# A change to a kernel

A Trainium2 kernel in raw Bass. Each change is traced through the code before it is run; then its result is given, and at the end why.

## The inputs

From the reference program:

~~~python
D_MODEL = 1024
BATCH = 1
SEQ = 512
DEPTH = 1
DEC_BATCH = 8
DEC_SEQ = 1
PAST_LEN = 2048
PAGE_SIZE = 128
N_META = 16
GLA_HEADS = 4
GLA_DK = 64
GLA_DV = 128
GLA_LOWRANK = 16
GLA_GATE_TAU = 16.0
GLA_CHUNK = 64
SWA_HEADS = 8
SWA_KV_HEADS = 2
SWA_HEAD_DIM = 64
SWA_GROUP = SWA_HEADS // SWA_KV_HEADS
WINDOW = 128
SWA_BLOCK = 128
NUM_BUCKETS = 32
MAX_DISTANCE = 128
N_EXPERTS = 32
TOP_K = 4
D_FF = 1024
SWIGLU_ALPHA = 1.702
SWIGLU_LIMIT = 7.0
MOE_BLOCK = 128
RMS_EPS = 1e-6
GLA_QK = GLA_HEADS * GLA_DK
GLA_V = GLA_HEADS * GLA_DV
SWA_Q = SWA_HEADS * SWA_HEAD_DIM
SWA_KV = SWA_KV_HEADS * SWA_HEAD_DIM
MIX_WIDTH = GLA_V + SWA_Q
IN_SIZES = (GLA_QK, GLA_QK, GLA_V, GLA_V, GLA_LOWRANK, SWA_Q, SWA_KV, SWA_KV)
D_IN = GLA_QK * 2 + GLA_V * 2 + GLA_LOWRANK + SWA_Q + SWA_KV * 2
kernel_name = "hymba_gla_swa_sink_moe_step"
_drawn_inputs = setup_inputs
def setup_inputs(seed: int = 0) -> dict:
    key = jax.random.key(seed)
    ks = iter(jax.random.split(key, 32))
    f32 = jnp.float32
    def nrm(shape, scale=1.0):
        return jax.random.normal(next(ks), shape, f32) * scale
    def gain(shape):
        return 1.0 + nrm(shape, 0.1)
    return {
        "x_prompt": nrm((BATCH, SEQ, D_MODEL)),
        "x_sample": nrm((DEC_BATCH, DEC_SEQ, D_MODEL)),
        "state_gla": nrm((DEPTH, DEC_BATCH, GLA_HEADS, GLA_DK, GLA_DV)),
        "cache_swa_k": nrm((DEPTH, DEC_BATCH, WINDOW, SWA_KV_HEADS, SWA_HEAD_DIM)),
        "cache_swa_v": nrm((DEPTH, DEC_BATCH, WINDOW, SWA_KV_HEADS, SWA_HEAD_DIM)),
        "meta_tokens": nrm((N_META, D_MODEL)),
        "rel_bias_table": nrm((NUM_BUCKETS, SWA_HEADS), 0.5),
        "g_mix": gain((DEPTH, D_MODEL)),
        "w_in": nrm((DEPTH, D_MODEL, D_IN), D_MODEL ** -0.5),
        "w_a_up": nrm((DEPTH, GLA_LOWRANK, GLA_QK), GLA_LOWRANK ** -0.5),
        "b_a": nrm((DEPTH, GLA_QK), 0.1),
        "g_gla_out": gain((DEPTH, GLA_DV)),
        "g_swa_out": gain((DEPTH, SWA_Q)),
        "attn_sinks": nrm((DEPTH, SWA_HEADS), 0.5),
        "w_out": nrm((DEPTH, MIX_WIDTH, D_MODEL), MIX_WIDTH ** -0.5),
        "g_ffn": gain((DEPTH, D_MODEL)),
        "w_router": nrm((DEPTH, D_MODEL, N_EXPERTS), D_MODEL ** -0.5),
        "b_router": nrm((DEPTH, N_EXPERTS), 0.01),
        "w_up": nrm((DEPTH, N_EXPERTS, D_MODEL, 2 * D_FF), D_MODEL ** -0.5),
        "b_up": nrm((DEPTH, N_EXPERTS, 2 * D_FF), 0.01),
        "w_down": nrm((DEPTH, N_EXPERTS, D_FF, D_MODEL), D_FF ** -0.5),
        "b_down": nrm((DEPTH, N_EXPERTS, D_MODEL), 0.01),
        "g_final": gain((D_MODEL,)),
    }
def setup_inputs(seed=0):
    import zlib
    import numpy as np
    out = dict(_drawn_inputs(seed))
    spreads = {}
    factors = {'attn_sinks': 8.0, 'b_up': 8.0, 'b_down': 8.0}
    for name, (base, spread) in spreads.items():
        noise = np.random.default_rng([zlib.crc32(name.encode()), seed]).standard_normal(out[name].shape)
        drawn = base * np.exp(spread * noise) if base else spread * noise
        out[name] = jnp.asarray(drawn.astype(out[name].dtype))
    for name, factor in factors.items():
        out[name] = (out[name] * factor).astype(out[name].dtype)
    return out
~~~

## The kernel

This version passes the check below. Parts that the changes do not touch are left out, as marked.

~~~python
import math
from contextlib import ExitStack
import concourse.bass as bass
from concourse import mybir
F32 = mybir.dt.float32
F32R = mybir.dt.float32r
BF16 = mybir.dt.bfloat16
I32 = mybir.dt.int32
U32 = mybir.dt.uint32
ALU = mybir.AluOpType
ACT = mybir.ActivationFunctionType
AX = mybir.AxisListType.X
P = 128
D = 1024
KT = D // P
SEQ, META, NS = 512, 16, 8
SMALL = META + NS
PT = SEQ // P
NTILE = PT + 1
T = SMALL + SEQ
HALF = T // 2
TOK = SEQ + NS
GH, DK, DV, LOWRANK, CHUNK = 4, 64, 128, 16, 64
QH, KVH, HD, WIN = 8, 2, 64, 128
NE, TOPK, FF = 32, 4, 1024
# ... lines 26 to 35 left out
SUB = 64
MAXBLK = NE + TOK * TOPK // SUB
BLKS = MAXBLK + 3
EXTRA = (TOK - 1) // SUB
FAR = 65536.0
UNIT = 2048
UPU, DNU = 8, 4
UPB = UPU + DNU
# ... lines 44 to 46 left out
SLOT = [9, 11, 10, 5, 6, 0, 1, 2, 3, 4, 7, 8]
def moe_layer(nc, x_prompt, x_sample, state_gla, cache_k, cache_v, meta, bias_tab, g_mix, w_in, w_a_up, b_a,
# ... lines 49 to 51 left out
    slot_dram = nc.dram_tensor("slot_outputs", (TOK * TOPK, D), F32, kind="Internal").ap()
# ... lines 53 to 55 left out
    rows = [SMALL] + [P] * PT
    cols = [(0, SMALL)] + [(SMALL + P * i, SMALL + P * (i + 1)) for i in range(PT)]
    with ExitStack() as ctx:
        def sem(name):
            return ctx.enter_context(nc.semaphore(name))
        base = (nc.sbuf_base + 31) // 32 * 32
        room = (nc.sbuf_usable_end - base) // 32 * 32
        ctx.enter_context(nc.sbuf_tensor("arena", [P, (room - 64) // 4], F32))
        class Region:
            def __init__(self, start, end):
                self.at, self.end = start, end
            def __call__(self, name, shape, dt=F32):
                n = math.prod(shape[1:]) * (2 if dt == BF16 else 4)
                t = nc.alloc_sbuf_tensor_at(name, list(shape), dt, offset=base + self.at)
                self.at += (n + 31) // 32 * 32
                assert self.at <= self.end, (name, self.at, self.end)
                return t
        RAW0, SPL0 = 0, UPB * UNIT * 4
        WORK0 = SPL0 + 8 * UNIT * 4
        KEEP0 = WORK0 + 9 * D * 4
        END = room - 64
# ... lines 77 to 89 stand in the diff
        sel_dn = keep("sel_dn", [P, SUB], BF16)
        shifted = keep("shifted", [P, NTILE])
        slot_cols = keep("slot_cols", [P, NTILE, 8], BF16)
        found = keep("found", [P, 2])
# ... lines 94 to 100 stand in the diff
        R = Region(SPL0, SPL0 + KT * T * 4)
        x_rows = R("x_rows", [P, HF])
        xT = R("xT", [P, UPU, SUB])
        aT = R("aT", [P, DNU, 2, SUB])
        aT_last = R("aT_last", [P, DNU, 2, SUB])
        act_g = R("act_g", [P, HF])
# ... lines 107 to 114 stand in the diff
        g_final_bc = R("g_final_bc", [P, D])
        t_sq = R("t_sq", [P, D])
# ... lines 117 to 122 stand in the diff
        w_c_cols = R("w_c_cols", [P, KT, GA - GV])
        w_d_cols = R("w_d_cols", [P, KT, DIN - SV])
        w_ab_end, w_c0 = RAW0 + KT * (SV - GA + GV) * 4, RAW0 + KT * (SV - GA + GV) * 4
        x_at = R.at
        x_sb = R("x_sb", [P, NTILE, D])
        R = Region(SPL0, KEEP0)
# ... lines 129 to 131 left out
        gla0 = R.at
# ... lines 133 to 139 left out
        B = Region(gla0 + 3 * 2 * T * 4, R.at)
# ... lines 141 to 145 left out
        t_x2 = [v_gate[:, t].rearrange("p a n -> p (a n)") for t in range(NTILE)]
# ... lines 147 to 162 left out
        before = R("before", [P, P], BF16)
# ... lines 164 to 176 left out
        B = Region(SPL0, SPL0 + KT * T * 4)
# ... lines 178 to 180 left out
        B = Region(gla0, gla0 + 3 * 2 * T * 4)
        gla_state = B("gla_state", [P, 9, 2, DV])
        k_diag = Region(RAW0, RAW0 + UNIT * 4)("k_diag", [SMALL, NS, 2 * P])
        B = Region(RAW0, w_ab_end)
        w_out_sb = B("w_out_sb", [P, KT, D])
        xr = B("xr", [P, D])
        B = Region(w_c0, x_at)
# ... lines 188 to 197 left out
        B = Region(x_at + D * 4, SPL0)
# ... lines 199 to 206 left out
        assert B.at == RAW0 + 11 * UNIT * 4
        kT_s = B("kT_s", [P, NS, P])
        mix_small = nc.alloc_sbuf_tensor_at("mix_small", [P, D], F32, offset=base + RAW0 + 11 * UNIT * 4)
        q_swa = B("q_swa", [P, NS, QH])
        var_small = B("var_small", [SMALL, D // 2])
        B = Region(tables_at, SPL0 + KT * T * 4)
        one_hot = B("one_hot", [P, TOPK, NE])
        one_hot_k = B("one_hot_k", [P, TOPK, NE])
# ... lines 215 to 219 left out
        key_many = B("key_many", [P, NE])
        weight = B("weight", [P, 2])
        own_pair = B("own_pair", [NE, 2, NE])
        own_cols = B("own_cols", [NE, 2])
        blocks_ahead = B("blocks_ahead", [NE, NE])
        blk_cols = B("blk_cols", [P, 4])
        zT = nc.alloc_sbuf_tensor_at("zT", [P, 2, T], F32, offset=base + gla0 + 6 * 2 * T * 4)
        z_l = nc.alloc_sbuf_tensor_at("z_l", [P, 2, T], F32, offset=base + gla0 + 3 * 2 * T * 4)
        scan_keep = nc.alloc_sbuf_tensor_at("scan_keep", [P, T], F32, offset=base + gla0 + 4 * 2 * T * 4)
        ps = ctx.enter_context(nc.psum_tensor("ps", [P, 8, 512], F32))
        ld_x = [sem(f"ld_x{t}") for t in range(NTILE)]
        ld_win = [sem(f"ld_win_{c}") for c in "abcd"]
        ld_tables, ld_gmix, ld_small, ld_biases = sem("ld_tables"), sem("ld_gmix"), sem("ld_small"), sem("ld_biases")
# ... lines 233 to 235 left out
        vec_psum, vec_ready, w_a_cleared = sem("vec_psum"), sem("vec_ready"), sem("w_a_cleared")
        consts, flanks, parts_made, scan_set = sem("consts"), sem("flanks"), sem("parts_made"), sem("scan_set")
# ... lines 238 to 241 left out
        rowp_psum, gv_copied, sig_made, sv_copied, gate_made = (
            sem("rowp_psum"), sem("gv_copied"), sem("sig_made"), sem("sv_copied"), sem("gate_made"))
# ... lines 244 to 252 left out
        m_var, m_root, mix_ready, mixT_psum, mixT_ready, out_psum, t_cleared = (
            sem("m_var"), sem("m_root"), sem("mix_ready"), sem("mixT_psum"), sem("mixT_ready"), sem("out_psum"), sem("t_cleared"))
        x2_var, x2_root, h2_ready, h2_stored = sem("x2_var"), sem("x2_root"), sem("h2_ready"), sem("h2_stored")
        h2T_psum, h2T_ready, lg_psum, top_ready, gate_exp, routed = (
            sem("h2T_psum"), sem("h2T_ready"), sem("lg_psum"), sem("top_ready"), sem("gate_exp"), sem("routed"))
# ... lines 258 to 263 stand in the diff
        hit_ready, list_psum, idx_ready, gathered = sem("hit_ready"), sem("list_psum"), sem("idx_ready"), sem("gathered")
        out_idx_ready, y_free, x_held = sem("out_idx_ready"), sem("y_free"), sem("x_held")
        xT_ready, x0_psum = sem("xT_ready"), sem("x0_psum")
# ... lines 267 to 270 left out
        y_ready, scattered = sem("y_ready"), sem("scattered")
        t_loaded, t_diags, t_pairs = [sem(f"t_loaded{t}") for t in range(NTILE)], sem("t_diags"), sem("t_pairs")
        t_rest_loaded, T_REST = ld_x, [48] + [32] * PT
        ld_gfinal, t_summed, t_root, t_y, t_stored = sem("ld_gfinal"), sem("t_summed"), sem("t_root"), sem("t_y"), sem("t_stored")
        dve_own, act_own, pool_own = sem("dve_own"), sem("act_own"), sem("pool_own")
        def bc(ap, axis, shape):
            return ap.unsqueeze(axis).to_broadcast(list(shape))
        def head(h):
            return slice(DK * (h % 2), DK * (h % 2) + DK), h // 2
# ... lines 280 to 284 left out
        NROWP = 2 + 3 * PT
        QUAD = [slice(32 * i, 32 * i + SMALL) for i in range(4)]
# ... lines 287 to 289 left out
        class Own:
            def __init__(self, eng, s, start=0):
                self.eng, self.s, self.start, self.n = eng, s, start, 0
            def step(self, ins):
                ins.then_inc(self.s, 1)
                self.n += 1
                return ins
            def settle(self):
                self.eng.wait_ge(self.s, self.start + self.n)
# ... lines 299 to 310 stand in the diff
            at = slice(b, b + 1) if isinstance(b, int) else bass.ds(b, 1)
            return e.value_load(blk_row[0:1, at], min_val=0, max_val=NE - 1)
        def is_new(e, b):
            at = slice(BLKS + b, BLKS + b + 1) if isinstance(b, int) else bass.ds(b + BLKS, 1)
            return e.value_load(blk_row[0:1, at], min_val=0, max_val=1)
        def column(b):
            return slice(b, b + 1) if isinstance(b, int) else bass.ds(b, 1)
        block = ctx.enter_context(nc.Block())
        @block.gpsimd
        def _(pool):
            own = Own(pool, pool_own)
            made = Own(pool, consts)
            pool.memset(ident[:], 0.0).then_inc(pool_own, 1)
# ... lines 324 to 333 left out
            made.do(pool.affine_select(out=before[:], in_=before[:], compare_op=ALU.is_gt, fill=0.0, base=0,
                               pattern=[[1, P]], channel_multiplier=-1))
            own.do(pool.affine_select(out=same_chunk[:], in_=same_chunk[:], compare_op=ALU.is_ge, fill=0.0, base=0,
                                      pattern=[[1, P]], channel_multiplier=-1))
            made.do(pool.memset(same_chunk[0:CHUNK, CHUNK:P], 0.0))
            made.do(pool.affine_select(out=row_ok[:], in_=row_ok[:], compare_op=ALU.is_ge, fill=0.0, base=-META,
                               pattern=[[0, 1]], channel_multiplier=1))
            made.do(pool.memset(ones_b[:], 1.0))
            made.do(pool.memset(ones_f[:], 1.0))
            made.do(pool.iota(slots_row[:], pattern=[[1, P]], base=0, channel_multiplier=0,
                      allow_small_or_imprecise_dtypes=True))
            made.do(pool.iota(pidx[:], pattern=[[0, 1]], base=0, channel_multiplier=1,
                      allow_small_or_imprecise_dtypes=True))
            for j in range(3):
                made.do(pool.iota(expert_of_row[NE * j:NE * j + NE, :], pattern=[[0, 1]], base=0, channel_multiplier=1,
# ... lines 349 to 355 stand in the diff
                          allow_small_or_imprecise_dtypes=True))
                made.do(pool.memset(slot_cols[:, t, 1:2], 2.0 * first))
                made.do(pool.iota(slot_cols[:, t, 4:5], pattern=[[0, 1]], base=0, channel_multiplier=2 * TOPK,
                          allow_small_or_imprecise_dtypes=True))
                made.do(pool.memset(slot_cols[:, t, 5:6], 2.0 * TOPK * first))
            made.do(pool.memset(slot_cols[:, :, 2:4], 0.0))
            made.do(pool.memset(slot_cols[:, :, 2:3], -FAR))
            made.do(pool.memset(slot_cols[:, :, 7:8], -FAR))
            made.do(pool.memset(slot_rank[:], 0.0))
# ... lines 365 to 371 stand in the diff
            pool.memset(scan_keep[:, META:SMALL], 0.0).then_inc(scan_set, 1)
            pool.memset(scan_keep[:, SMALL:T:CHUNK], 0.0).then_inc(scan_set, 1)
            pool.drain().then_inc(mixer_left, 1)
            pool.wait_ge(mix_ready, NTILE)
            pool.wait_ge(o_psum, NTILE)
            own.do(pool.memset(x_rows[:], 0.0))
            pool.sem_inc(y_free, 1)
            pool.wait_ge(h2_stored, 16 * NTILE)
            last_row = pool.to_reg(2 * TOK - 1)
            last_out = pool.to_reg(2 * TOK * TOPK - 1)
# ... lines 382 to 394 left out
            def scatter(b, out_idx, y_rows):
                pool.wait_ge(y_ready, b + 2)
                pool.wait_ge(out_idx_ready, b + 1)
                pool.sem_inc(rows_asked, 1)
                pool.indirect_dma_start(slot_halves, bass.IndirectOffsetOnAxis(ap=out_idx[:, 0:1], axis=0),
                                        y_rows[:], None, bounds_check=last_out,
                                        oob_is_err=False).then_inc(scattered, 16)
            gather(0)
            pool.wait_ge(mixer_left, 4)
            gather(1)
            gather(2)
# ... lines 406 to 419 stand in the diff
                src = w_up[0, column(e)].rearrange("a (p c) n -> c p (a n)", c=UPU)[j]
                if cond is None:
                    sp.dma_start(raw[:, SLOT[j], :], src).then_inc(landed[j], 16)
                else:
                    sp.sem_inc(weights_asked, 1)
                    sp.dma_start(raw[:, SLOT[j], :], src, cond=cond).then_inc(landed[j], 16)
            def load_down(e, j, cond):
                src = w_down[0, column(e)].rearrange("a (p c r) n -> c p (a r n)", c=DNU, r=2)[j]
                if cond is None:
                    sp.dma_start(raw[:, SLOT[UPU + j], :], src).then_inc(landed[UPU + j], 16)
                else:
                    sp.sem_inc(weights_asked, 1)
                    sp.dma_start(raw[:, SLOT[UPU + j], :], src, cond=cond).then_inc(landed[UPU + j], 16)
            sp.dma_start(x_sb[0:META, 0, :], meta).then_inc(ld_x[0], 16)
            sp.dma_start(x_sb[META:SMALL, 0, :], x_sample.rearrange("b s d -> (b s) d")).then_inc(ld_x[0], 16)
            for i in range(PT):
# ... lines 436 to 447 left out
            sp.dma_start(xr[0:META, :], meta).then_inc(ld_xr, 16)
            sp.dma_start(xr[META:SMALL, :], x_sample.rearrange("b s d -> (b s) d")).then_inc(ld_xr, 16)
            sp.wait_ge(sv_copied, 1)
            sp.dma_start(v_s[WIN - 1:WIN, :, :], sv[META:SMALL, 0, :]).then_inc(ld_new_rows, 16)
            sp.wait_ge(rowsT_copied, 1)
            sp.dma_start(k_s[WIN - 1:WIN, :, :], sk_rows_s[META:SMALL, :]).then_inc(ld_new_rows, 16)
# ... lines 454 to 473 left out
            sp.wait_ge(rowp_psum, NROWP)
            sp.dma_start(g_ffn_bc[:], g_ffn[0:1, :].to_broadcast([P, D])).then_inc(ld_attn, 16)
# ... lines 476 to 480 left out
            for t in range(NTILE):
                n, lo = (NS, META) if t == 0 else (P, 0)
                first = SEQ if t == 0 else P * (t - 1)
                if t == PT:
# ... lines 485 to 488 left out
                    sp.wait_ge(max_ready, PT)
                    load_up(0, 2, None)
                    sp.wait_ge(pv_psum, PT)
# ... lines 492 to 509 left out
            nb = block_count(sp)
            e_up, new_up = expert(sp, 1), is_new(sp, 1)
            for j in range(UPU):
                sp.wait_ge(up_used, j + 1)
                load_up(e_up, j, new_up)
            sp.dma_start(g_final_bc[:], g_final.rearrange("(a n) -> a n", a=1).to_broadcast([P, D])).then_inc(ld_gfinal, 16)
            with sp.Fori(2, nb) as b:
                e_up, new_up = expert(sp, b), is_new(sp, b)
                e_dn, new_dn = expert(sp, b - 1), is_new(sp, b - 1)
                for j in range(UPU):
                    sp.wait_ge(up_used, UPU * b + (j + 1 - UPU))
                    load_up(e_up, j, new_up)
                for j in range(DNU):
                    sp.wait_ge(dn_used, DNU * b + (j + 1))
                    load_down(e_dn, j, new_dn)
            e_dn, new_dn = expert(sp, nb - 1), is_new(sp, nb - 1)
            for j in range(DNU):
# ... lines 527 to 537 stand in the diff
                sp.dma_start(dst, t_x2[t][first_row:first_row + n, :]).then_inc(t_stored, 16)
            sp.wait_ge(t_stored, 16 * NTILE)
        @block.scalar
        def _(act):
            own = Own(act, act_own)
            with nc.allow_non_contiguous_dma(reason="columns of small tables"):
                act.dma_start(tab_sb[:], bias_tab).then_inc(ld_tables, 16)
                act.dma_start(hot_sb[:], bucket_hot).then_inc(ld_tables, 16)
                act.dma_start(vec_rows[0:KT, :], g_mix[0].rearrange("(k p) -> k p", p=P)).then_inc(ld_gmix, 16)
                act.dma_start(vec_rows[KT:KT + GH, :], g_gla[0:1, :].to_broadcast([GH, P])).then_inc(ld_gmix, 16)
                act.dma_start(vec_rows[KT + GH:2 * KT, :], g_swa[0].rearrange("(k p) -> k p", p=P)).then_inc(ld_gmix, 16)
                act.dma_start(vec_rows[2 * KT:NVEC, :], b_a[0].rearrange("(k p) -> k p", p=P)).then_inc(ld_gmix, 16)
            for t in range(NTILE):
                r = rows[t]
# ... lines 552 to 554 left out
                act.activation(x_sb[0:r, t, :], x_sb[0:r, t, :], ACT.Copy, scale=stat[0:r, 10 + t:11 + t]).then_inc(hn_ready, 1)
# ... lines 556 to 562 left out
            with nc.allow_non_contiguous_dma(reason="columns of small tables"):
# ... lines 564 to 567 left out
                act.dma_start(sink_bc[:], sinks[0:1, :].to_broadcast([P, QH])).then_inc(ld_small, 16)
            act.wait_ge(flanks, 2)
            act.dma_start(skew_dram, skew_src[:, :, :]).then_inc(skew_written, 16)
            act.wait_ge(vec_ready, 1)
            def copy_colp(n):
                name = COLP[n // 2][0]
                half = slice(HALF * (n % 2), HALF * (n % 2) + HALF)
# ... lines 575 to 601 left out
            act.activation(e_pos[:], decay[:], ACT.Exp, scale=1.0 / TAU).then_inc(exps_ready, 1)
            act.activation(kd[:], decay[:], ACT.Exp, scale=-1.0 / TAU).then_inc(exps_ready, 1)
            act.activation(ks[:], ks[:], ACT.Exp, scale=1.0 / TAU).then_inc(exps_ready, 1)
# ... lines 605 to 608 left out
            act.wait_ge(rowp_psum, 2)
            act.wait_ge(parts_made, 1)
            for i in range(2):
                half = slice(GH * DV // 2 * i, GH * DV // 2 * (i + 1))
# ... lines 613 to 615 left out
            for i in range(2):
                half = slice(GH * DV // 2 * i, GH * DV // 2 * (i + 1))
# ... lines 618 to 622 left out
            def take_gv(t):
                act.wait_ge(rowp_psum, 3 * t)
                act.activation(gv[:, t, :], ps[:, 4, :], ACT.Copy).then_inc(gv_copied, 1)
            def take_gate(t):
                act.wait_ge(rowp_psum, 3 * t + 1)
                act.activation(gate[:, t, :], ps[:, 5, :], ACT.Sigmoid).then_inc(sig_made, 1)
            def take_sv(t):
                act.wait_ge(rowp_psum, 3 * t + 2)
                act.activation(sv[:, t, :], ps[:, 6, 0:P], ACT.Copy).then_inc(sv_copied, 1)
            take_gv(1)
            take_gate(1)
            for hf in range(2):
                act.wait_ge(ksT_psum, hf + 1)
                act.activation(kT_s[:, 4 * hf:4 * hf + 4, :], ps[:, hf, :].rearrange("p (b j) -> p b j", b=4),
                               ACT.Copy).then_inc(ksT_copied, 1)
# ... lines 638 to 640 left out
            act.activation(small_s[:, 2, :], small_s[:, 1, :], ACT.Exp).then_inc(s_exp, 1)
            for t in range(2, NTILE):
                take_gv(t)
                take_gate(t)
# ... lines 645 to 650 stand in the diff
                for h in range(QH):
                    act.activation(probs[:, h, w0:2 * P], probs[:, h, w0:2 * P], ACT.Exp, bias=soft[:, 1, h:h + 1],
                                   accum_out=soft[:, 2, h:h + 1]).then_inc(exp_done, 1)
                act.activation(soft[:, 3, :], soft[:, 3, :], ACT.Exp).then_inc(exp_done, 1)
            def move_pT(t):
                for q in range(4):
                    g, part = q // 2, q % 2
                    n = META if t == 1 and part == 0 else P
                    act.wait_ge(pT_psum, 4 * (t - 1) + q + 1)
                    act.activation(pT[0:n, q, :, :], ps[0:n, 4 + part, :].rearrange("p (h q) -> p h q", h=4),
                                   ACT.Copy).then_inc(pT_copied, 1)
            def x2_rms(t):
                r = rows[t]
                if t == 0:
                    act.wait_ge(out_psum, 1)
                    for i in range(4):
                        act.activation(h2[0:SMALL, 256 * i:256 * i + 256], ps[QUAD[i], 6, 0:256], ACT.Copy).then_inc(small_out, 1)
                act.wait_ge(x2_var, t + 1)
                act.activation(norm[0:r, 25:26], norm[0:r, 24:25], ACT.Sqrt).then_inc(x2_root, 1)
            def finish(t):
                r = rows[t]
                for hf in range(2):
                    act.wait_ge(h2T_psum, 2 * t + hf + 1)
                    act.activation(mixT[:, 4 * hf:4 * hf + 4, 0:r],
                                   ps[:, 4 + hf, :].rearrange("p (k q) -> p k q", k=4)[:, :, 0:r], ACT.Copy).then_inc(h2T_ready, 1)
                act.wait_ge(top_ready, t + 1)
                act.activation(norm[0:r, 32:36], top_v[0:r, 0:TOPK], ACT.Exp, bias=norm[0:r, 40:41],
                               accum_out=norm[0:r, 41:42]).then_inc(gate_exp, 1)
            for t in range(NTILE):
                if t < PT:
                    softmax(t + 1)
                x2_rms(t)
                if t < PT:
                    move_pT(t + 1)
                    roots(t + 1)
                finish(t)
            act.drain().then_inc(mixer_left, 1)
            def hold(b):
                act.wait_ge(gathered, 16 * b + 16)
                act.wait_ge(xT_ready, 16 * b)
                act.activation(x_hold[:], x_rows[:], ACT.Copy).then_inc(x_held, 1)
            def sigmoid(b):
                act.wait_ge(g_ready, b + 1)
                act.activation(act_s[:], act_g[:], ACT.Sigmoid, scale=ALPHA).then_inc(sigm_ready, 1)
            def y_out(b):
                act.wait_ge(dn_used, DNU * b + 3 * DNU)
                act.wait_ge(y_free, b + 1)
                act.activation(y_rows[:], ps[:, 2, :], ACT.Copy).then_inc(y_ready, 1)
            act.sem_inc(y_ready, 1)
            act.wait_ge(x0_psum, 1)
            for h in range(2):
                act.activation(xT[SUB * h:SUB * h + SUB], ps[0:SUB, 3:5, :].rearrange("p a (c h s) -> p h (a c) s", c=4, h=2)[:, h],
                               ACT.Copy).then_inc(xT_ready, 8)
# ... lines 704 to 706 left out
            act.wait_ge(table_made, 1)
            nb = block_count(act)
            with act.Fori(1, nb) as b:
# ... lines 710 to 720 stand in the diff
                own.do(act.activation(t_sq[0:r, :], t_x2[t][0:r, :], ACT.Square, accum_out=t_stat[0:r, t, 0:1]))
                act.activation(t_stat[0:r, t, 1:2], t_stat[0:r, t, 0:1], ACT.Sqrt, scale=1.0 / D, bias=t_eps[0:r, :]).then_inc(t_root, 1)
        @block.vector
        def _(dve):
            own = Own(dve, dve_own)
            step, settle, do = own.step, own.settle, own.do
            junk = v_gate[:, NTILE - 1].rearrange("p a n -> p (a n)")
            def x_variance(t):
                r = rows[t]
# ... lines 730 to 732 left out
                do(dve.tensor_scalar(stat[0:r, t:t + 1], stat[0:r, t:t + 1], 1.0 / D, EPS, ALU.mult, ALU.add))
                dve.sem_inc(x_var, 1)
            def x_inverse(t):
                r = rows[t]
                dve.wait_ge(x_root, t + 1)
                dve.reciprocal(stat[0:r, 10 + t:11 + t], stat[0:r, 5 + t:6 + t]).then_inc(x_rstd, 1)
            def take_hT(t):
                a, z = cols[t]
                for hf in range(2):
                    dve.wait_ge(hT_psum, 2 * t + hf + 1)
                    dve.tensor_tensor(hT[:, 4 * hf:4 * hf + 4, a:z],
                                      ps[:, 4 + (2 * t + hf) % 4, :].rearrange("p (k q) -> p k q", k=4)[:, :, 0:z - a],
                                      bc(g_mixT[:, 4 * hf:4 * hf + 4], 2, [P, 4, z - a]), ALU.mult).then_inc(hT_ready, 1)
# ... lines 746 to 750 left out
            dve.wait_ge(vec_psum, 1)
            do(dve.tensor_copy(vecT[:], ps[:, 3, 0:NVEC]))
            dve.sem_inc(vec_ready, 1)
# ... lines 754 to 770 left out
            dve.tensor_copy(bias_parts[two, :], b_stage[two, :]).then_inc(parts_made, 1)
# ... lines 772 to 797 left out
            dve.wait_ge(consts, NCONST)
# ... lines 799 to 815 left out
            for g in range(KVH):
                half = slice(HD * g, HD * g + HD)
# ... lines 818 to 858 left out
            dve.tensor_tensor(p_s[:], p_s[:], bc(small_s[:, 3, :], 2, [QH, NS, WIN]), ALU.mult).then_inc(s_probs, 1)
            take_states(1)
            def mask_gla(t):
                dve.wait_ge(a_psum, t)
                for i in range(2):
                    dve.tensor_tensor(a_gla[:, i:GH:2, :], ps[:, 2 + i, 0:256].rearrange("p (h q) -> p h q", h=2),
                                      bc(same_chunk[:], 1, [P, 2, P]), ALU.mult).then_inc(a_masked, 1)
# ... lines 866 to 934 left out
            def take_mixT(t):
                r = rows[t]
                for hf in range(2):
# ... lines 938 to 940 left out
                    dve.tensor_tensor(mixT[:, 4 * hf:4 * hf + 4, 0:r],
                                      ps[:, 4 + hf, :].rearrange("p (k q) -> p k q", k=4)[:, :, 0:r],
                                      bc(g_outT[:, 4 * hf:4 * hf + 4], 2, [P, 4, r]), ALU.mult).then_inc(mixT_ready, 1)
            def residual(t):
                r = rows[t]
                x2 = t_x2[t]
# ... lines 947 to 1026 left out
            def compare():
                everywhere = [P, NTILE, 2, SUB]
                dve.tensor_tensor(hit[:], slots_row[:, 0:SUB].unsqueeze(1).unsqueeze(1).to_broadcast(everywhere),
                                  shifted[:].unsqueeze(2).unsqueeze(2).to_broadcast(everywhere), ALU.is_equal).then_inc(hit_ready, 1)
# ... lines 1031 to 1055 left out
            dve.tensor_scalar(sel_up[:], expert_of_row[:].to_broadcast([P, SUB]), 0.0, None, ALU.is_equal).then_inc(sel_up_ready, 1)
# ... lines 1057 to 1087 left out
            step(dve.tensor_scalar(one_hot[:, 1, :], start, pidx[:], None, ALU.is_equal))
            step(dve.tensor_scalar(one_hot[:, 3, :], start, pidx[:], None, ALU.is_le))
            settle()
            do(dve.scalar_tensor_tensor(one_hot[:, 3, :], blk_end[:], pidx[:], one_hot[:, 3, :], ALU.is_gt, ALU.mult))
            step(dve.tensor_tensor(one_hot[:, 0, :], one_hot[:, 3, :], slots_row[:, 0:NE], ALU.mult))
            step(dve.tensor_tensor(one_hot[:, 2, :], start, one_hot[:, 3, :], ALU.mult))
            settle()
            do(dve.tensor_reduce(blk_cols[:, 0:3], one_hot[:, 0:3, :], AX, ALU.add))
            do(dve.tensor_scalar(blk_cols[:, 2:3], blk_cols[:, 2:3], pidx[:], -float(SUB), ALU.subtract, ALU.mult))
            for i in range(3):
                step(dve.tensor_scalar(blk_diag[:, i, :], ident[0:BLKS, 0:BLKS], blk_cols[0:BLKS, i:i + 1], None, ALU.mult))
            settle()
            dve.sem_inc(over_made, 1)
            dve.wait_ge(over_psum, 1)
            step(dve.tensor_copy(blk_expert[:], ps[:, 1, 0:BLKS]))
# ... lines 1103 to 1108 stand in the diff
            dve.wait_ge(mixer_left, 4)
            def pick_outputs(b):
                dve.wait_ge(y_free, b + 1)
                dve.tensor_copy(out_idx[:], out_idx_all[:, column(b)]).then_inc(out_idx_ready, 1)
            def select(dst, b, s):
                dve.tensor_tensor(dst[:], expert_of_row[:].to_broadcast([P, SUB]), blk_expert[:, column(b)].to_broadcast([P, SUB]),
                                  ALU.is_equal).then_inc(s, 1)
            def clamp(b):
                dve.wait_ge(up_used, UPU * b + UPU)
# ... lines 1118 to 1124 left out
            def turn(dst_at, src_at, done):
                for side in range(2):
                    for group in range(2):
                        rows_in = slice(SUB * side + 32 * group, SUB * side + 32 * group + 32)
# ... lines 1129 to 1131 left out
            def turn_x(b, part):
# ... lines 1133 to 1135 left out
                dve.wait_ge(up_used, UPU * b + (last - UPU))
# ... lines 1137 to 1155 left out
            nb = block_count(dve)
            with dve.Fori(1, nb) as b:
                STEPS = 5
                o = Own(dve, dve_own, b * STEPS + (before_loop - STEPS))
                dve.wait_ge(dn_used, DNU * b + DNU)
                turn_a(b - 1, aT)
# ... lines 1162 to 1171 left out
                dve.wait_ge(dn_bias_done, b)
                select(sel_dn, b, sel_dn_ready)
                assert o.n == STEPS, o.n
# ... lines 1175 to 1181 stand in the diff
                dve.wait_ge(t_root, t + 1)
                do(dve.reciprocal(t_stat[0:r, t, 2:3], t_stat[0:r, t, 1:2]))
# ... lines 1184 to 1203 stand in the diff
            pe.wait_ge(ld_tables, 32)
            for h in range(QH):
                mm(ps[:, h // 4, P * (h % 4):P * (h % 4) + P], tab_sb[:, h:h + 1].to_broadcast([BUCKETS, P]), hot_sb[:],
                   start=True, stop=True)
            mm(ps[0:QH, 2, 0:WIN], tab_sb[:], hot_sb[:], start=True, stop=True).then_inc(skew_psum, 1)
            pe.wait_ge(consts, 1)
            pe.wait_ge(ld_gmix, 64)
            pe.transpose(ps[:, 3, 0:NVEC], vec_rows[:], ident[0:NVEC, 0:NVEC]).then_inc(vec_psum, 1)
            for t in range(NTILE):
                r = rows[t]
# ... lines 1214 to 1223 left out
            pe.wait_ge(vec_ready, 1)
            def column_product(n):
                name, w, c0 = COLP[n // 2]
                half = slice(HALF * (n % 2), HALF * (n % 2) + HALF)
# ... lines 1228 to 1251 left out
            ins.then_inc(rowp_psum, 1)
# ... lines 1253 to 1255 left out
            ins.then_inc(rowp_psum, 1)
            def row_product(t, w, c0, n, bank):
# ... lines 1258 to 1260 left out
                ins.then_inc(rowp_psum, 1)
# ... lines 1262 to 1272 left out
            def state_products(p):
                if p:
                    pe.wait_ge(state_made, 2 * p - 1)
                    pe.wait_ge(gv_copied, p + 1)
                    pe.wait_ge(sv_copied, min(p + 1, PT))
                for c in ((0,) if p == 0 else (2 * p - 1, 2 * p)):
                    t, r0, n = (0, 0, META) if c == 0 else (p, CHUNK * ((c - 1) % 2), CHUNK)
                    for h in range(GH):
                        part, pair = head(h)
# ... lines 1282 to 1301 left out
            for b in range(NS):
                for h in range(GH):
                    part, pair = head(h)
                    at = 256 * (b % 2) + DV * pair
# ... lines 1306 to 1325 left out
            for h in range(GH):
                part, pair = head(h)
# ... lines 1328 to 1350 left out
            def score(t):
# ... lines 1352 to 1358 left out
                for h in (0, 4, 1, 5, 2, 6, 3, 7):
                    g = h // 4
                    half = slice(HD * g, HD * g + HD)
# ... lines 1362 to 1369 left out
            def gla_weights(t):
                pe.wait_ge(max_ready, t)
                a, z = cols[t]
                for h in range(GH):
                    part, pair = head(h)
                    ins = mm(ps[:, 2 + h % 2, P * pair:P * pair + P], kd[part, pair, a:z], qd[part, pair, a:z], start=True, stop=True)
                ins.then_inc(a_psum, 1)
            def gla(t):
                a, z = cols[t]
                pe.wait_ge(a_masked, 2 * t)
                for h in range(GH):
                    part, pair = head(h)
# ... lines 1382 to 1486 left out
            mm(ps[:, 2, 0:NE], ones_f[0:NE, :], blocks_ahead[:], start=True, stop=True).then_inc(order_psum, 1)
# ... lines 1488 to 1501 left out
            def up(b):
# ... lines 1503 to 1508 left out
                for j in range(UPU):
                    pe.wait_ge(landed[j], 16 * b + 16)
                    for bank in range(2):
                        for i in range(2):
                            c = FF * bank + HF * i
                            ins = mm(ps[SUB * i:SUB * i + SUB, bank, :], xT[:, j, :],
                                     raw[:, SLOT[j], c:c + HF], start=False, stop=(j == UPU - 1))
                    ins.then_inc(up_used, 1)
                    if isinstance(b, int):
                        if j in (1, 5):
# ... lines 1519 to 1525 stand in the diff
                pe.wait_ge(aT_ready, 8 * b + 8)
                for j in range(DNU):
                    pe.wait_ge(landed[UPU + j], 16 * b + 16)
                    for r in range(2):
                        for i in range(2):
                            ins = mm(ps[SUB * i:SUB * i + SUB, 2, :], aT[:, j, r, :],
# ... lines 1532 to 1537 stand in the diff
            nb = block_count(pe)
# ... lines 1539 to 1560 stand in the diff
_OUTS = [(1, SEQ, D), (NS, 1, D), (1, 1, GH, DK, DV), (1, 1, WIN, KVH, HD), (1, 1, WIN, KVH, HD), (1, NS, GH, DK, DV),
         (1, NS, WIN, KVH, HD), (1, NS, WIN, KVH, HD)]
def _bucket(dist):
    exact = BUCKETS // 2
# ... lines 1565 to 1588 left out
~~~

## The check

Each version is built for the chip and then run in the instruction-level simulator with its race detector on. The run must end, and the outputs must be finite and agree with the reference within bounds. A version can fail by a data race, a semaphore race, a deadlock, NaN or inf, wrong values, a read of memory that it has not written, or a refusal by the build. The simulator fills memory that was never written with NaN and refuses most reads of bytes that still belong to an earlier tile. The race detector takes semaphore waits and drains, with what follows from them, as order. Queue order serves between TensorE's matmuls and transposes, except in the row-tile case below; on another engine it does not order a compute instruction's write after an earlier compute instruction's read, whatever the distance. It also counts as data races, when nothing orders them, two engines on one PSUM bank and 32-partition quadrant, reads included; two matmuls from different row tiles of one tiling mode into one bank and quadrant; and two Pool instructions in which different Q7 cores both read or both write the same 16 partitions, the cores being counted from each operand's start partition. A wait on an engine's compute instruction covers its earlier compute instructions. Most reads of SBUF or PSUM bytes last written under another tensor's name are refused, padding included.

## Change 1, to the kernel above

~~~diff
--- before.py
+++ after.py
@@ -77,13 +77,15 @@
         keep = Region(KEEP0, END)
         ident = keep("ident", [P, P])
         slots_row = keep("slots_row", [P, P])
+        bias_at = keep.at
         bias_parts = keep("bias_parts", [P, 3 * D], BF16)
+        zeros = nc.alloc_sbuf_tensor_at("zeros", [P, D], F32, offset=base + bias_at)
         pos_table = keep("pos_table", [P, NTILE, NE])
         slot_rank = keep("slot_rank", [P, NTILE, NE], BF16)
         gates = keep("gates", [P, NTILE, TOPK])
         blk_expert = keep("blk_expert", [P, BLKS])
         blk_start = keep("blk_start", [P, BLKS])
-        blk_row = keep("blk_row", [1, 2 * BLKS + 1], I32)
+        blk_row = keep("blk_row", [1, 2 * BLKS + 2], I32)
         expert_of_row = keep("expert_of_row", [P, 1])
         hit = keep("hit", [P, NTILE, 2, SUB], BF16)
         sel_up = keep("sel_up", [P, SUB], BF16)
@@ -94,7 +96,6 @@
         far_half = keep("far_half", [P, 1])
         row_idx = keep("row_idx", [P, 1], I32)
         out_idx = keep("out_idx", [P, 1], I32)
-        out_idx_last = keep("out_idx_last", [P, 1], I32)
         out_idx_all = keep("out_idx_all", [P, BLKS], I32)
         R = Region(RAW0, SPL0)
         raw = R("raw", [P, UPB, UNIT])
@@ -107,8 +108,6 @@
         act_s = R("act_s", [P, HF])
         act_l = R("act_l", [P, HF])
         y_rows = R("y_rows", [P, HF])
-        R = Region(RAW0, SPL0)
-        t_slots = [R(f"t_slots{i}", [P, TOPK, D]) for i in range(NTILE)]
         R = Region(SPL0 + KT * T * 4, WORK0 - 4 * D)
         x_hold = R("x_hold", [P, HF])
         y_last = R("y_last", [P, HF])
@@ -117,6 +116,16 @@
         t_diag = R("t_diag", [P, NTILE, 2, P])
         t_eps = R("t_eps", [P, 1])
         t_stat = R("t_stat", [P, NTILE, 4])
+        t_small = R("t_small", [P, TOPK, D])
+        t_shift = R("t_shift", [P, NTILE])
+        t_rank = R("t_rank", [P, NTILE, TOPK])
+        t_gate = R("t_gate", [P, NTILE])
+        t_hit = R("t_hit", [P, NTILE, 2, SUB])
+        t_hitT = R("t_hitT", [P, NTILE, P])
+        T_UNITS = [None, (0, 1), (5, 6), (9, 10), (2, 11)]
+        assert all(u in SLOT[:UPU] for pair in T_UNITS[1:] for u in pair)
+        def slot_pair(t, i):
+            return t_small[:, 2 * i:2 * i + 2, :] if t == 0 else raw[:, T_UNITS[t][i], :].rearrange("p (k n) -> p k n", k=2)
         R = Region(RAW0, SPL0)
         w_a_cols = R("w_a_cols", [P, KT, SV - GA])
         w_b_cols = R("w_b_cols", [P, KT, GV])
@@ -258,6 +267,8 @@
         pos_psum, over_made, over_psum, table_made = sem("pos_psum"), sem("over_made"), sem("over_psum"), sem("table_made")
         order_made, order_psum = sem("order_made"), sem("order_psum")
         mixer_left = sem("mixer_left")
+        slots_cleared, CLEARED = ld_tables, 3 * 16
+        hits_made, hitT_psum, hitT_copied = parts_made, vec_psum, vec_ready
         landed = [sem(f"landed{j}") for j in range(UPB)]
         rows_asked, weights_asked = sem("rows_asked"), sem("weights_asked")
         up_used, dn_used = sem("up_used"), sem("dn_used")
@@ -299,12 +310,14 @@
             def do(self, ins):
                 self.step(ins)
                 self.settle()
-        NCONST = 20 + 4 * NTILE
+        NCONST = 21 + 4 * NTILE
         def pair_bank(t):
-            return 2 * (t % 3)
+            return (0, 4, 6, 2, 0)[t]
         NB_ROW = blk_row[0:1, 2 * BLKS:2 * BLKS + 1]
         def block_count(e):
             return e.value_load(NB_ROW, min_val=NE, max_val=MAXBLK)
+        def scattered_blocks(e):
+            return e.value_load(blk_row[0:1, 2 * BLKS + 1:2 * BLKS + 2], min_val=NE - 1, max_val=MAXBLK - 1)
         def expert(e, b):
             if isinstance(b, int) and b == 0:
                 return 0
@@ -349,7 +362,7 @@
                           allow_small_or_imprecise_dtypes=True))
             made.do(pool.memset(expert_of_row[3 * NE:P, :], -1.0))
             made.do(pool.memset(m_keep[:], 0.0))
-            assert made.n == NCONST - 4 * NTILE - 7
+            assert made.n == NCONST - 4 * NTILE - 8
             for t in range(NTILE):
                 first = SEQ - META if t == 0 else P * (t - 1)
                 made.do(pool.iota(slot_cols[:, t, 0:1], pattern=[[0, 1]], base=0, channel_multiplier=2,
@@ -365,7 +378,7 @@
             made.do(pool.memset(far_half[0:SUB, :], FAR))
             made.do(pool.memset(far_half[SUB:P, :], FAR + 1.0))
             made.do(pool.memset(gates[:], 0.0))
-            own.do(pool.memset(bias_parts[3 * NE:P, :], 0.0))
+            made.do(pool.memset(bias_parts[3 * NE:P, :], 0.0))
             pool.wait_ge(skew_written, 16)
             own.do(pool.memset(scan_keep[:], 1.0))
             pool.memset(scan_keep[:, 0:1], 0.0).then_inc(scan_set, 1)
@@ -406,14 +419,14 @@
             pool.wait_ge(table_made, 1)
             nb = block_count(pool)
             gather(3)
+            pool.wait_ge(slots_cleared, CLEARED)
             scatter(0, out_idx, y_rows)
             with pool.Fori(2, nb) as b:
                 gather(b + 2)
                 pool.wait_ge(scattered, 16 * b - 16)
                 pool.sem_inc(y_free, 1)
                 scatter(b - 1, out_idx, y_rows)
-            scatter(nb - 1, out_idx_last, y_last)
-            pool.memset(t_slots[0][0:META, :, :], 0.0).then_inc(t_cleared, 1)
+            pool.memset(t_small[0:META, :, :], 0.0).then_inc(t_cleared, 1)
         @block.sync
         def _(sp):
             def load_up(e, j, cond):
@@ -527,11 +540,12 @@
                 sp.wait_ge(dn_used, DNU * nb + (j + 1))
                 load_down(e_dn, j, new_dn)
             parts = [(NS, META, SEQ)] + [(P, 0, P * i) for i in range(PT)]
-            sp.wait_ge(scattered, 16 * nb)
+            sp.wait_ge(up_used, UPU * nb)
+            sp.wait_ge(scattered, 16 * scattered_blocks(sp))
             for t, (n, first_row, token) in enumerate(parts):
                 slots = slot_dram[TOPK * token:TOPK * (token + n), :].rearrange("(p k) n -> p k n", k=TOPK)
-                sp.dma_start(t_slots[t][first_row:first_row + n, 0:2, :], slots[:, 0:2, :]).then_inc(t_loaded[t], 16)
-                sp.dma_start(t_slots[t][first_row:first_row + n, 2:4, :], slots[:, 2:4, :]).then_inc(t_rest_loaded[t], 16)
+                sp.dma_start(slot_pair(t, 0)[first_row:first_row + n], slots[:, 0:2, :]).then_inc(t_loaded[t], 16)
+                sp.dma_start(slot_pair(t, 1)[first_row:first_row + n], slots[:, 2:4, :]).then_inc(t_rest_loaded[t], 16)
             for t, (n, first_row, token) in enumerate(parts):
                 dst = y_s.rearrange("b s d -> (b s) d") if t == 0 else y_p[0, token:token + n, :]
                 sp.wait_ge(t_y, t + 1)
@@ -645,6 +659,9 @@
                 take_sv(t)
                 if t == 3:
                     roots(0)
+                    act.wait_ge(consts, NCONST)
+                    act.dma_start(slot_dram.rearrange("(p k) n -> p k n", p=NE),
+                                  bc(zeros[3 * NE:P, :], 1, [NE, TOK * TOPK // NE, D])).then_inc(slots_cleared, 16)
             def softmax(t):
                 act.wait_ge(max_ready, t)
                 w0 = P - META if t == 1 else 0
@@ -710,11 +727,14 @@
                 sigmoid(b)
                 hold(b + 2)
                 y_out(b - 1)
+            for t in range(1, NTILE):
+                for k in range(2):
+                    act.activation(t_diag[:, t, k, :], ident[:], ACT.Copy, scale=gates[:, t, 2 + k:3 + k]).then_inc(t_diags, 1)
+            act.wait_ge(hitT_psum, 2)
+            act.activation(t_hitT[:, 0:4, :], ps[:, 3, :].rearrange("p (t q) -> p t q", t=4), ACT.Copy).then_inc(hitT_copied, 1)
+            act.activation(t_hitT[:, 4, :], ps[:, 4, 0:P], ACT.Copy).then_inc(hitT_copied, 1)
             act.wait_ge(dn_used, DNU * nb + 2 * DNU)
             act.activation(y_last[:], ps[:, 2, :], ACT.Copy).then_inc(y_ready, 1)
-            for t in range(NTILE):
-                for k in range(2):
-                    act.activation(t_diag[:, t, k, :], ident[:], ACT.Copy, scale=gates[:, t, 2 + k:3 + k]).then_inc(t_diags, 1)
             for t in range(NTILE):
                 r = rows[t]
                 act.wait_ge(t_summed, t + 1)
@@ -1103,6 +1123,7 @@
             step(dve.tensor_copy(blk_start[:], ps[:, 1, 2 * BLKS:3 * BLKS]))
             step(dve.tensor_copy(blk_row[0:1, 0:2 * BLKS], ps[0:1, 1, 0:2 * BLKS]))
             step(dve.tensor_copy(blk_row[0:1, 2 * BLKS:2 * BLKS + 1], blk_cols[0:1, 3:4]))
+            step(dve.tensor_scalar(blk_row[0:1, 2 * BLKS + 1:2 * BLKS + 2], blk_cols[0:1, 3:4], -1.0, None, ALU.add))
             settle()
             dve.sem_inc(table_made, 1)
             dve.sem_inc(mixer_left, 1)
@@ -1175,7 +1196,17 @@
             own = Own(dve, dve_own, nb * STEPS + (before_loop - STEPS))
             step, do, settle = own.step, own.do, own.settle
             turn_a(nb - 1, aT_last)
-            dve.tensor_copy(out_idx_last[:], out_idx_all[:, column(nb - 1)]).then_inc(out_idx_ready, 1)
+            e = expert(dve, nb - 1)
+            step(dve.tensor_scalar(t_shift[:].unsqueeze(2), pos_table[:, :, column(e)], blk_start[:, column(nb - 1)], None, ALU.subtract))
+            step(dve.tensor_tensor(t_rank[:], bc(slots_row[:, 0:2 * TOPK:2], 1, [P, NTILE, TOPK]),
+                                   slot_rank[:, :, column(e)].to_broadcast([P, NTILE, TOPK]), ALU.is_equal))
+            settle()
+            step(dve.tensor_tensor(t_hit[:], slots_row[:, 0:SUB].unsqueeze(1).unsqueeze(1).to_broadcast([P, NTILE, 2, SUB]),
+                                   t_shift[:].unsqueeze(2).unsqueeze(2).to_broadcast([P, NTILE, 2, SUB]), ALU.is_equal))
+            do(dve.tensor_tensor(t_rank[:], t_rank[:], gates[:], ALU.mult))
+            do(dve.tensor_reduce(t_gate[:], t_rank[:], AX, ALU.add))
+            dve.tensor_tensor(t_hit[:], t_hit[:], t_gate[:].unsqueeze(2).unsqueeze(2).to_broadcast([P, NTILE, 2, SUB]),
+                              ALU.mult).then_inc(hits_made, 1)
             do(dve.memset(t_eps[:], EPS))
             def last_norm(t):
                 r = rows[t]
@@ -1184,20 +1215,37 @@
                 dve.wait_ge(ld_gfinal, 16)
                 dve.scalar_tensor_tensor(t_x2[t][0:r, :], t_x2[t][0:r, :], t_stat[0:r, t, 2:3], g_final_bc[0:r, :], ALU.mult,
                                          ALU.mult).then_inc(t_y, 1)
-            for t in range(NTILE):
-                r = rows[t]
-                x2, y4 = t_x2[t], t_slots[t]
+            def weigh_slots(t):
+                r = rows[t]
+                x2 = t_x2[t]
                 dve.wait_ge(t_loaded[t], 16)
                 if t == 0:
                     dve.wait_ge(t_cleared, 1)
-                for k in range(2):
-                    do(dve.scalar_tensor_tensor(x2[0:r, :], y4[0:r, k, :], gates[0:r, t, k:k + 1], x2[0:r, :], ALU.mult, ALU.add))
+                    dve.wait_ge(t_rest_loaded[0], T_REST[0])
+                for k in range(TOPK if t == 0 else 2):
+                    do(dve.scalar_tensor_tensor(x2[0:r, :], slot_pair(t, k // 2)[0:r, k % 2, :], gates[0:r, t, k:k + 1], x2[0:r, :],
+                                                ALU.mult, ALU.add))
+            def add_products(t):
+                r = rows[t]
                 dve.wait_ge(t_pairs, t + 1)
-                do(dve.tensor_tensor(x2[0:r, :], ps[0:r, pair_bank(t):pair_bank(t) + 2, :].rearrange("p a n -> p (a n)"), x2[0:r, :], ALU.add))
+                do(dve.tensor_tensor(t_x2[t][0:r, :], ps[0:r, pair_bank(t):pair_bank(t) + 2, :].rearrange("p a n -> p (a n)"),
+                                     t_x2[t][0:r, :], ALU.add))
                 dve.sem_inc(t_summed, 1)
-                if t:
-                    last_norm(t - 1)
-            last_norm(NTILE - 1)
+            weigh_slots(0)
+            weigh_slots(1)
+            weigh_slots(2)
+            add_products(0)
+            weigh_slots(3)
+            add_products(1)
+            last_norm(0)
+            weigh_slots(4)
+            add_products(2)
+            last_norm(1)
+            add_products(3)
+            last_norm(2)
+            add_products(4)
+            last_norm(3)
+            last_norm(4)
         @block.tensor
         def _(pe):
             mm = nc.tensor.matmul
@@ -1519,7 +1567,7 @@
                             find(b + 1 + j // 5)
                     elif j == 3:
                         find(b + 2)
-            def down(b, aT):
+            def down(b, aT, turn_hits=None):
                 pe.wait_ge(sel_dn_ready, b + 1)
                 pe.wait_ge(y_ready, b + 1)
                 bias(2, 2 * FF, sel_dn).then_inc(dn_bias_done, 1)
@@ -1532,6 +1580,15 @@
                                      raw[:, SLOT[UPU + j], D * r + HF * i:D * r + HF * i + HF], start=False,
                                      stop=(j == DNU - 1 and r == 1))
                     ins.then_inc(dn_used, 1)
+                    if turn_hits and j == 2:
+                        turn_hits()
+            def turn_hits():
+                pe.wait_ge(hits_made, 2)
+                for t in range(NTILE):
+                    r = rows[t]
+                    ins = pe.transpose(ps[:, 3 + t // 4, P * (t % 4):P * (t % 4) + r], t_hit[0:r, t].rearrange("p a s -> p (a s)"),
+                                       ident[0:r, 0:r])
+                ins.then_inc(hitT_psum, 1)
             pe.sem_inc(dn_used, 2 * DNU)
             up(0)
             pe.wait_ge(table_made, 1)
@@ -1539,22 +1596,31 @@
             with pe.Fori(1, nb) as b:
                 up(b)
                 down(b - 1, aT)
-            down(nb - 1, aT_last)
-            pe.wait_ge(y_ready, nb + 1)
-            for i in range(6):
-                mm(ps[:, 7, :], ident[:], xT[:].rearrange("p k q -> p (k q)"), start=True, stop=True)
-            pe.wait_ge(t_diags, 2 * NTILE)
-            pe.wait_ge(t_cleared, 1)
-            for t in range(NTILE):
+            down(nb - 1, aT_last, turn_hits)
+            def rest_slots(t):
                 r = rows[t]
                 pe.wait_ge(t_rest_loaded[t], T_REST[t])
-                if t >= 3:
-                    pe.wait_ge(t_summed, t - 2)
+                if t == 4:
+                    pe.wait_ge(t_summed, 1)
                 for n in range(2):
                     for k in range(2):
-                        ins = mm(ps[0:r, pair_bank(t) + n, :], t_diag[0:r, t, k, 0:r], t_slots[t][0:r, 2 + k, 512 * n:512 * n + 512],
-                                 start=(k == 0), stop=(k == 1))
+                        mm(ps[0:r, pair_bank(t) + n, :], t_diag[0:r, t, k, 0:r], slot_pair(t, 1)[0:r, k, 512 * n:512 * n + 512],
+                           start=(k == 0), stop=False)
+            def last_rows(t):
+                r = rows[t]
+                for n in range(2):
+                    half = slice(SUB * n, SUB * n + SUB)
+                    ins = mm(ps[0:r, pair_bank(t) + n, :], t_hitT[half, t, 0:r], y_last[half, :], start=(t == 0), stop=True)
                 ins.then_inc(t_pairs, 1)
+            pe.wait_ge(hitT_copied, 3)
+            pe.wait_ge(t_diags, 2 * PT)
+            rest_slots(1)
+            pe.wait_ge(y_ready, nb + 1)
+            last_rows(0)
+            last_rows(1)
+            for t in range(2, NTILE):
+                rest_slots(t)
+                last_rows(t)
 _INS = ["x_prompt", "x_sample", "state_gla", "cache_swa_k", "cache_swa_v", "meta_tokens", "rel_bias_table", "g_mix",
         "w_in", "w_a_up", "b_a", "g_gla_out", "g_swa_out", "attn_sinks", "w_out", "g_ffn", "w_router", "b_router",
         "w_up", "b_up", "w_down", "b_down", "g_final"]
~~~

### Trace

1. The hunks in order.
 - keep region: `bias_at` is taken, and `zeros` [P, D] F32 is allocated at the bytes of `bias_parts`. `blk_row` grows by one element.
 - `out_idx_last` and `t_slots` go. New `t_small`, `t_shift`, `t_rank`, `t_gate`, `t_hit`, `t_hitT`, `T_UNITS` and `slot_pair` appear.
 - Semaphores: `slots_cleared` = `ld_tables` with target 48; `hits_made` = `parts_made`, `hitT_psum` = `vec_psum`, `hitT_copied` = `vec_ready`.
 - `NCONST` goes from 20 to 21 plus 4 * NTILE; `pair_bank` becomes (0, 4, 6, 2, 0); `scattered_blocks` is new.
 - Pool: the `bias_parts` memset counts in `consts`; there is a wait on `slots_cleared`; the last scatter goes; the small memset moves to `t_small`.
 - SP: waits on `up_used` and on one scatter fewer; loads go to `slot_pair`.
 - ACT: a DMA from `zeros` into `slot_dram`; the diagonals move earlier and skip t = 0; bank 3 and bank 4 are copied to `t_hitT`.
 - DVE: one more `blk_row` cell, gated hits of the last block, and a reordered tail.
 - PE: hit transposes in banks 3 and 4, then `rest_slots` and `last_rows`.

2. Space. `Region(SPL0 + KT * T * 4, WORK0 - 4 * D)` starts 8 * 536 * 4 = 17152 bytes after SPL0 and ends 65536 - 4096 = 61440 after it, giving 44288 bytes. Use, with HF = 512 as the [P, HF] copies of one bank imply: `x_hold` 2048, `y_last` 2048, `g_final_bc` 4096, `t_sq` 4096, `t_diag` 5120, `t_eps` 32, `t_stat` 96, `t_small` 16384, `t_shift` 32, `t_rank` 96, `t_gate` 32, `t_hit` 2560, `t_hitT` 2560. The sum is 39200, which fits. `BLKS` = 65 + 3 = 68, so `blk_row` goes from 548 to 552 bytes, both padded to 576. The keep region shrinks by the 32 bytes of `out_idx_last`.

3. The constant count. After the assert on `made.n` come 4 * NTILE = 20 calls in the loop, then three `slot_cols` memsets, `slot_rank`, two `far_half`, `gates` and now `bias_parts`: 8. The assert subtracts 8 and NCONST rose by one, so they agree.

4. The clearing DMA. ACT at t == 3 runs `act.wait_ge(consts, NCONST)` and then copies `bc(zeros[3 * NE:P, :], 1, [NE, TOK * TOPK // NE, D])` to `slot_dram`. Shapes: 528 * 4 / 32 = 66 rows per partition, [32, 66, 1024] on both sides. A repeated source is allowed; the Trainium skill's DMA page forbids only a destination that names an element twice. Is the memset ordered before the read? Its increment of `consts` is the last of the NCONST, and ACT waits for them all. The order is there, and the bit pattern of BF16 zeros read as F32 is zero.

5. Who writes those bytes under the name `zeros`? `zeros` is made by `nc.alloc_sbuf_tensor_at("zeros", [P, D], F32, offset=base + bias_at)`, with `bias_at = keep.at` taken just before `bias_parts`. It covers bytes 0 to 4095 of the 6144 bytes of `bias_parts`. The write on partitions 96 to 127 is `made.do(pool.memset(bias_parts[3 * NE:P, :], 0.0))`, under the name `bias_parts`. The name `zeros` enters the kernel with this diff, so no unchanged left-out line can write it, and the diff uses it once more only, in the DMA, as a source. So the DMA reads 32 partitions of 4096 bytes, each last written under another tensor's name. The check refuses exactly that. `slot_pair` for t >= 1 and `t_x2`, by contrast, are views of `raw` and `v_gate` and keep one name. This finding does not depend on the schedule: the wait on `consts` makes the memset the last writer of those partitions before the read, or leaves `bias_parts` data in any case.

6. The shared semaphores. `ld_tables` gets 32 from the two table loads; PE waits for 32 before the skew products. Could the third DMA help to fill that? ACT issues it after `take_gv(3)`, which waits for `rowp_psum` 9, later in PE's program than the wait for 32. No. `parts_made` has one shown increment, so `hits_made` 2 is the new one. `vec_psum` 2 and `vec_ready` 3 follow in the same way, the latter from two ACT copies. These close on the printed lines.

7. Scatters. Pool issues block 0 and then b - 1 for b = 2 to nb - 1, so nb - 1 in all. With nb = 40 that is 39, and `scattered_blocks` reads nb - 1 = 39 from the cell that DVE writes before `table_made`. SP's wait is met, with full DMA completion counts.

8. Reuse of `raw`. `T_UNITS` names units 0, 1, 5, 6, 9, 10, 2, 11, which are all in `SLOT[:8]` = 9, 11, 10, 5, 6, 0, 1, 2. `sp.wait_ge(up_used, UPU * nb)` means that block nb - 1 has finished with them, as PE counts 8 for each of nb blocks. The down units 3, 4, 7, 8 stay untouched.

9. Banks in the tail. The hits go to bank 3 (t = 0 to 3) and bank 4 (t = 4) while `down(nb - 1)` fills bank 2. ACT reads 3 and 4 after `hitT_psum`; `rest_slots(1)` writes 4 and 5 after `hitT_copied` 3. Is bank 2 free for t = 3? PE waits for `y_ready` nb + 1 before that, so the `y_last` copy is over. Tile 4 reuses 0 and 1 after `t_summed` 1. `last_rows` sends row tile 0 only to the first bank of a pair and row tile 64 only to the second, so those two never share a bank. Earlier DVE use of banks 3 and 4 stands partly in left-out lines.

10. Accumulation. For t >= 1 `rest_slots` opens each bank with `start=(k == 0)` and `last_rows` adds with `stop=True`; for t = 0 `last_rows` starts, and DVE weighs all four slots itself. In `t_small` rows 0 to 15 come from Pool and 16 to 23 from SP, both waited for through `t_cleared`, `t_loaded[0]` and `t_rest_loaded[0]` 48. The last block's own slots read zero from the cleared `slot_dram`, so its product is counted once.

11. Weighing. Space, counts, shared semaphores and tail banks hold as far as printed. The one certain fault is in step 5: the ACT DMA that clears `slot_dram` reads `zeros`, a name that nothing writes, over bytes that belong to `bias_parts`. It is met in the mixer phase, before any of the new tail work, on every schedule. The forecast is a refused read of bytes held under another tensor's name.

Verdict before the run: it reads memory that it has not written, or goes out of bounds (chance of passing: 6 in 100).

### Result

The version read memory that it had not written, or went out of bounds.

~~~text
RuntimeError: Attempt to read data for sbuf tensor zeros_52 (id: 10) accessed memory that's potentially conflicting with
  - bias_parts_51 (line 69, 
~~~

## Trying a fix

Step 5 found this fault. `zeros_52` in the message is the source of the clearing DMA, and `bias_parts_51` is the name that its bytes were written under; the text is cut after "line 69,". A repair can give `zeros` bytes of its own with its own memset. Partitions 96 to 127 beside the one-row `blk_row` are unused.

~~~diff
--- before.py
+++ after.py
@@ -78,7 +78,5 @@
         ident = keep("ident", [P, P])
         slots_row = keep("slots_row", [P, P])
-        bias_at = keep.at
         bias_parts = keep("bias_parts", [P, 3 * D], BF16)
-        zeros = nc.alloc_sbuf_tensor_at("zeros", [P, D], F32, offset=base + bias_at)
         pos_table = keep("pos_table", [P, NTILE, NE])
         slot_rank = keep("slot_rank", [P, NTILE, NE], BF16)
@@ -86,4 +84,5 @@
         blk_expert = keep("blk_expert", [P, BLKS])
         blk_start = keep("blk_start", [P, BLKS])
+        zeros = nc.alloc_sbuf_tensor_at("zeros", [P, D // 8], F32, offset=base + keep.at)
         blk_row = keep("blk_row", [1, 2 * BLKS + 2], I32)
         expert_of_row = keep("expert_of_row", [P, 1])
@@ -379,4 +378,5 @@
             made.do(pool.memset(far_half[SUB:P, :], FAR + 1.0))
             made.do(pool.memset(gates[:], 0.0))
+            own.do(pool.memset(zeros[3 * NE:P, :], 0.0))
             made.do(pool.memset(bias_parts[3 * NE:P, :], 0.0))
             pool.wait_ge(skew_written, 16)
@@ -661,6 +661,6 @@
                     roots(0)
                     act.wait_ge(consts, NCONST)
-                    act.dma_start(slot_dram.rearrange("(p k) n -> p k n", p=NE),
-                                  bc(zeros[3 * NE:P, :], 1, [NE, TOK * TOPK // NE, D])).then_inc(slots_cleared, 16)
+                    act.dma_start(slot_dram.rearrange("(p k) (a n) -> p (k a) n", p=NE, a=8),
+                                  bc(zeros[3 * NE:P, :], 1, [NE, TOK * TOPK // NE * 8, D // 8])).then_inc(slots_cleared, 16)
             def softmax(t):
                 act.wait_ge(max_ready, t)
~~~

`zeros` takes 512 of the 576 bytes of `blk_row`, whose writes touch partition 0 only, so the DMA reads what the new memset wrote. Pool settles that memset before the last `consts` increment, so `NCONST` stays. Both sides are [32, 528, 128]. The risks are a check that ignores partitions, the merged group (k a), and a fault in the new tail, such as banks 3 and 4 against left-out lines, that the refusal hid. A pass is more likely than not. Chance of passing: 66 in 100.

The patched version passed the check.

The pass confirms that the check accepts `zeros` at partitions 96 to 127 of the bytes of `blk_row`; the patched version was not run on a chip. It removes the refused read and adds no cross-engine wait. The program still clears `slot_dram` with zeros as before, so the patch satisfies the check and most likely repairs nothing that a chip would meet. It gives up 4096-byte source rows for 512-byte ones. The forecast misstates two numbers: for "576 bytes" the true size is 544, and for "[32, 528, 128]" it is [32, 520, 128]. Free bytes elsewhere would serve too.

## Why change 1 failed

The deciding rule is the check's: most reads of bytes last written under another tensor's name are refused, whatever the order and whatever the values. Before the change `bias_parts` had these bytes to itself and no clearing DMA existed, so writer and reader shared one name.

On a chip the old DMA would most likely have read zeros (not run). The memset is ordered before it through `consts`, and an all-zero BF16 pattern is also F32 zero. Only the checker objects.

The trace in hindsight. Step 5 decided it, by looking for a write under the new name. Step 4 had already closed order and bit pattern.

Recounted: 39200 of 44288 bytes, eight calls after the assert, and nb - 1 scatters are right. Two steps have false numbers, because `TOK` is 512 + 8 = 520. In step 2 `MAXBLK` is 32 + 2080 // 64 = 64 and `BLKS` is 67, so `blk_row` goes from 540 to 544 bytes, both padded to 544. In step 4 the DMA has 520 * 4 / 32 = 65 rows per partition and the shape [32, 65, 1024] on both sides, not 66 rows from 528. Neither changes the verdict: the space still fits and the two sides still agree.

The first result settles only the refused read, since the run stopped there. The patched version keeps every line of the new tail and passes, so no second fault in steps 6 to 10 shows in that run. Step 9 left DVE's earlier use of banks 3 and 4 to left-out lines; the pass shows no conflict there, but does not say which of those waits prevents one.

To carry over. When a change lays a new tensor over bytes that an existing tensor holds, find the last write of the bytes before each read and see that it was made under the name that is read; for most reads, ordered and correct bytes last written under the other name do not satisfy this check.
